# A change to a kernel

A Trainium2 kernel in Tile. Each change is traced through the code before it is run; then its result is given, and at the end why.

## The inputs

From the reference program:

~~~python
D_MODEL = 1024
BATCH = 1
SEQ = 256
DEPTH = 1
POOL_WIDTH = D_MODEL // 2
POOL_WINDOWS = (2, 4, 8, 16)
N_POOL_GROUPS = len(POOL_WINDOWS)
POOL_GROUP = POOL_WIDTH // N_POOL_GROUPS
N_HEADS = 8
HEAD_DIM = 64
ATTN_WIDTH = N_HEADS * HEAD_DIM
MOBA_BLOCK = 256
MOBA_TOPK = 3
Q_CHUNK = 32
D_FF = 4 * D_MODEL
N_BRANCHES = 2
IN_WIDTH = POOL_WIDTH + 3 * ATTN_WIDTH + N_BRANCHES * D_MODEL
EPS = 1e-6
NEG = -1e30
kernel_name = "hybrid_pool_moba_gated_block"
_drawn_inputs = setup_inputs
def setup_inputs(seed: int = 0) -> dict:
    key = jax.random.key(seed)
    ks = jax.random.split(key, 16)
    f32 = jnp.float32
    def nrm(k, shape, fan_in):
        return jax.random.normal(k, shape, f32) * (fan_in ** -0.5)
    def gain(k, shape):
        return 1.0 + 0.02 * jax.random.normal(k, shape, f32)
    L = DEPTH
    return {
        "x": jax.random.normal(ks[0], (BATCH, SEQ, D_MODEL), f32),
        "norm_mix_pre": gain(ks[1], (L, D_MODEL)),
        "w_in": nrm(ks[2], (L, D_MODEL, IN_WIDTH), D_MODEL),
        "b_gate": 0.01 * jax.random.normal(ks[3], (L, N_BRANCHES * D_MODEL), f32),
        "pool_w": nrm(ks[4], (L, N_POOL_GROUPS, POOL_GROUP, POOL_GROUP), POOL_GROUP),
        "pool_scale": gain(ks[5], (L, POOL_WIDTH)),
        "w_branch_pool": nrm(ks[6], (L, POOL_WIDTH, D_MODEL), POOL_WIDTH),
        "w_branch_attn": nrm(ks[7], (L, ATTN_WIDTH, D_MODEL), ATTN_WIDTH),
        "w_out": nrm(ks[8], (L, D_MODEL, D_MODEL), D_MODEL),
        "norm_mix_post": gain(ks[9], (L, D_MODEL)),
        "norm_mlp_pre": gain(ks[10], (L, D_MODEL)),
        "w_up": nrm(ks[11], (L, D_MODEL, D_FF), D_MODEL),
        "w_down": nrm(ks[12], (L, D_FF, D_MODEL), D_FF),
        "norm_mlp_post": gain(ks[13], (L, D_MODEL)),
    }
def setup_inputs(seed=0):
    import zlib
    import numpy as np
    out = dict(_drawn_inputs(seed))
    spreads = {}
    factors = {'norm_mix_pre': 3.095,
     'b_gate': 23.742,
     'pool_scale': 10.784,
     'norm_mix_post': 10.387,
     'norm_mlp_pre': 44.023,
     'norm_mlp_post': 54.194}
    for name, (base, spread) in spreads.items():
        noise = np.random.default_rng([zlib.crc32(name.encode()), seed]).standard_normal(out[name].shape)
        drawn = base * np.exp(spread * noise) if base else spread * noise
        out[name] = __import__('jax').numpy.asarray(drawn.astype(out[name].dtype))
    for name, factor in factors.items():
        out[name] = (out[name] * factor).astype(out[name].dtype)
    return out
~~~

## The kernel

This version passes the check below.

~~~python
from contextlib import ExitStack
import concourse.bass as bass
import concourse.tile as tile
from concourse import mybir
from concourse.masks import make_identity
from concourse._compat import with_exitstack
F32 = mybir.dt.float32
F32R = mybir.dt.float32r
BF16 = mybir.dt.bfloat16
AF = mybir.ActivationFunctionType
ALU = mybir.AluOpType
AX = mybir.AxisListType
ENG = mybir.EngineType
P = 128
D = 1024
S = 256
NT = S // P
KD = D // P
H = 8
DH = 64
PW = 512
AW = 512
NG = 4
DFF = 4096
EPS = 1e-6
QSCALE = DH ** -0.5
MASKED = -1e33
@with_exitstack
def hybrid_block(ctx: ExitStack, tc: tile.TileContext, x, norm_mix_pre, w_in, b_gate, pool_w, pool_scale,
                 w_branch_pool, w_branch_attn, w_out, norm_mix_post, norm_mlp_pre, w_up, w_down,
                 norm_mlp_post, out):
    nc = tc.nc
    ctx.enter_context(tc.manual_schedule(engines={ENG.PE, ENG.Activation, ENG.DVE, ENG.SP, ENG.Pool}))
    const = ctx.enter_context(tc.tile_pool(name="const", bufs=1))
    act = ctx.enter_context(tc.tile_pool(name="act", bufs=1))
    wraw = ctx.enter_context(tc.tile_pool(name="wraw", bufs=3))
    wspl = ctx.enter_context(tc.tile_pool(name="wspl", bufs=4))
    junk = ctx.enter_context(tc.tile_pool(name="junk", bufs=1))
    small = ctx.enter_context(tc.tile_pool(name="small", bufs=2))
    psum = ctx.enter_context(tc.tile_pool(name="psum", bufs=8, space=bass.MemoryType.PSUM))
    def bank(name):
        return psum.tile([P, 512], F32, tag="bank", name=name)
    mix = ExitStack()
    mixer = mix.enter_context(tc.tile_pool(name="mixer", bufs=1))
    fill = nc.const_aps.tensor(1.0, [P, P], BF16)
    busy = bank("busy")
    def keep_busy(n):
        for _ in range(n):
            nc.tensor.matmul(busy[:, 0:P], fill, fill, start=True, stop=True)
    keep_busy(24)
    eps = const.tile([P, 1], F32, name="eps")
    nc.vector.memset(eps, EPS)
    warm = const.tile([P, 1], F32, name="warm")
    nc.scalar.activation(warm, eps, AF.Sqrt)
    ident = const.tile([P, P], F32, name="ident")
    make_identity(nc, ident)
    class Block:
        def __init__(self, w, k0, nk, c0, n, name, by=None):
            self.w, self.k0, self.nk, self.c0, self.n, self.name, self.by = w, k0, nk, c0, n, name, by or nk
        def load(self, k=0):
            if k == 0:
                self.raw = wraw.tile([P, self.nk, self.n], F32, tag="raw", name=self.name + "_r")
            r0 = (self.k0 + k) * P
            nc.sync.dma_start(self.raw[:, k:k + self.by, :], self.w[
                r0:r0 + self.by * P, self.c0:self.c0 + self.n].rearrange("(k p) c -> p k c", p=P))
        def allot(self):
            self.hi = wspl.tile([P, self.nk, self.n], F32R, tag="hi", name=self.name + "_h")
            self.lo = wspl.tile([P, self.nk, self.n], F32R, tag="lo", name=self.name + "_l")
        def split_hi(self, k=0):
            s = slice(k, k + self.by)
            nc.scalar.activation(self.hi[:, s, :], self.raw[:, s, :], AF.Copy)
        def split_lo(self, eng, k=0, c=slice(None)):
            s = slice(k, k + self.by)
            eng.tensor_tensor(self.lo[:, s, c], self.raw[:, s, c], self.hi[:, s, c].bitcast(F32), ALU.subtract)
        def split(self, shared):
            self.allot()
            for k in range(0, self.nk, self.by):
                self.split_piece(k, shared)
        def split_piece(self, k, shared):
            self.split_hi(k)
            if shared:
                self.share_lo(k)
            else:
                self.split_lo(nc.vector, k)
        def share_lo(self, k):
            cut = self.n * 11 // 16
            self.split_lo(nc.vector, k, slice(0, cut))
            self.split_lo(nc.gpsimd, k, slice(cut, self.n))
        def load_all(self):
            for k in range(0, self.nk, self.by):
                self.load(k)
    NCH = DFF // 512
    order = []
    def group(w, c0, n, rows, name, by=None):
        nk = 2048 // n
        g = [Block(w, k0, nk, c0, n, f"{name}_{k0}", by) for k0 in range(rows.start, rows.stop, nk)]
        order.extend(g)
        return g
    all_k = range(0, KD)
    bv = [Block(w_in[0], k0, 4, PW + 2 * AW, 512, f"v_{k0}", by=1) for k0 in (0, 4)]
    bq = group(w_in[0], PW, 512, all_k, "q", by=2)
    bk = group(w_in[0], PW + AW, 512, all_k, "k")
    bp = group(w_in[0], 0, 512, all_k, "p")
    bg = [group(w_in[0], PW + 3 * AW + 512 * i, 512, all_k, f"g{i}") for i in range(4)]
    bb = [group(w[0], c * 512, 512, range(0, 4), f"b{n}{c}")
          for c in range(2) for n, w in (("p", w_branch_pool), ("a", w_branch_attn))]
    bo = group(w_out[0], 0, D, all_k, "o")
    bu, bd = [None] * NCH, [None] * NCH
    for j in (0, 1):
        bu[j] = group(w_up[0], j * 512, 512, all_k, f"up{j}")
    for j in range(NCH):
        bd[j] = group(w_down[0], 0, D, range(4 * j, 4 * j + 4), f"dn{j}")
        if j + 2 < NCH:
            bu[j + 2] = group(w_up[0], (j + 2) * 512, 512, all_k, f"up{j + 2}")
    done = [0, 0]
    shared = [b for g in bb + bg[0:3] + [bq, bp, bo, bu[0], bu[1]] for b in g]
    def load_next():
        if done[0] < len(order):
            order[done[0]].load_all()
            done[0] += 1
    def next_block():
        done[1] += 1
        return order[done[1] - 1]
    def split_next(n=1):
        for _ in range(n):
            if done[1] < len(order):
                b = next_block()
                b.split(b in shared)
                load_next()
    x_sb = act.tile([P, NT, D], F32, name="x_sb")
    def load_x(t, n):
        c = slice(n * 512, (n + 1) * 512)
        nc.sync.dma_start(x_sb[:, t, c], x[0, t * P:(t + 1) * P, c])
    class Columns:
        def __init__(self, name, parts, tag):
            self.name, self.parts = name, parts
            self.n = sum(n for _, n in parts)
            self.row = mixer.tile([self.n, P], F32, tag=tag, name=name + "_row")
            self.col = const.tile([P, self.n], F32, name=name + "_col")
        def load(self):
            at = 0
            for src, n in self.parts:
                nc.sync.dma_start(self.row[at:at + n, :], src[0].rearrange("(k p) -> k p", p=P))
                at += n
        def turn(self):
            ps = bank(self.name + "_ps")
            nc.tensor.transpose(ps[:, 0:self.n], self.row, ident[0:self.n, 0:self.n])
            nc.vector.tensor_copy(self.col, ps[:, 0:self.n])
        def __getitem__(self, k):
            return self.col[:, k:k + 1]
    g_mix = Columns("g_mix", [(norm_mix_pre, KD)], "oTh")
    others = Columns("others", [(norm_mlp_pre, KD), (pool_scale, NG), (b_gate, 16)], "oTl")
    G_MLP, P_SCALE, B_GATE = 0, KD, KD + NG
    def load_v(k):
        bv[k // 4].load(k % 4)
    load_x(0, 0)
    g_mix.load()
    load_v(0)
    load_v(1)
    load_x(1, 0)
    load_v(2)
    load_x(0, 1)
    load_v(3)
    load_x(1, 1)
    for k in range(4, KD):
        load_v(k)
    load_next()
    others.load()
    dist = const.tile([P, 384], F32, name="dist")
    nc.gpsimd.iota(dist[:, 0:256], pattern=[[1, 256]], base=-P, channel_multiplier=-1,
                   allow_small_or_imprecise_dtypes=True)
    nc.gpsimd.iota(dist[:, 256:384], pattern=[[1, P]], base=0, channel_multiplier=-1,
                   allow_small_or_imprecise_dtypes=True)
    nc.gpsimd.affine_select(out=dist[:, 0:256], in_=dist[:, 0:256], compare_op=ALU.is_ge, fill=MASKED,
                            base=P, pattern=[[-1, 256]], channel_multiplier=1)
    nc.gpsimd.affine_select(out=dist[:, 256:384], in_=dist[:, 256:384], compare_op=ALU.is_ge, fill=MASKED,
                            base=0, pattern=[[-1, P]], channel_multiplier=1)
    def mm3(ps, whl, rhl, start, stop, last=0):
        (wh, wl), (rh, rl) = whl, rhl
        second, third = ((wh, rl), (wl, rh)) if last == 0 else ((wl, rh), (wh, rl))
        nc.tensor.matmul(ps, wh, rh, start=start, stop=False, skip_group_check=True)
        nc.tensor.matmul(ps, *second, start=False, stop=False, skip_group_check=True)
        nc.tensor.matmul(ps, *third, start=False, stop=stop, skip_group_check=True)
    def mm3_wide(pss, xhl, whl, start, stop):
        (xh, xl), (wh, wl) = xhl, whl
        for n, ps in enumerate(pss):
            c = slice(n * 512, (n + 1) * 512)
            nc.tensor.matmul(ps, xh, wh[:, c], start=start, stop=False, skip_group_check=True)
            nc.tensor.matmul(ps, xh, wl[:, c], start=False, stop=False, skip_group_check=True)
        for n, ps in enumerate(pss):
            c = slice(n * 512, (n + 1) * 512)
            nc.tensor.matmul(ps, xl, wh[:, c], start=False, stop=stop, skip_group_check=True)
    def tokens(hl, k, t):
        c = slice(t * P, (t + 1) * P)
        return hl[0][:, k, c], hl[1][:, k, c]
    def wide(blocks, k):
        b = blocks[k // 2]
        return b.hi[:, k % 2, :], b.lo[:, k % 2, :]
    def narrow(blocks, k, c=slice(0, 512)):
        b = blocks[k // 4]
        return b.hi[:, k % 4, c], b.lo[:, k % 4, c]
    def placed(pool, blocks, tag, name, at, room=128):
        t = pool.tile([P, blocks * S + room], F32R, tag=tag, name=name)
        return t[:, at:at + blocks * S].rearrange("p (k s) -> p k s", k=blocks)
    def two(ps):
        return ps.rearrange("p (n s) -> p n s", n=2)
    def halves():
        return [(n, slice(n * 512, (n + 1) * 512)) for n in range(2)]
    def sumsq_act(src, ss, scale=1.0):
        o = junk.tile([P, 512], BF16, name="scr_a")[:, 0:src.shape[1]]
        nc.scalar.activation(o, src, AF.Square, scale=scale, accum_out=ss)
    def sumsq_dve(src, ss):
        o = junk.tile([P, 512], BF16, name="scr_v")[:, 0:src.shape[1]]
        nc.vector.scalar_tensor_tensor(o, src, 1.0, src, op0=ALU.mult, op1=ALU.mult, accum_out=ss)
    def sumsq(src, ss):
        sumsq_act(src[:, 0:512], ss[:, 0:1])
        sumsq_act(src[:, 512:768], ss[:, 1:2])
        sumsq_dve(src[:, 768:D], ss[:, 2:3])
    def rstd(ss, rr):
        m = small.tile([P, 1], F32, name="m")
        nc.vector.tensor_scalar(m, ss[:, 0:1], ss[:, 1:2], ss[:, 2:3], op0=ALU.add, op1=ALU.add)
        yield
        sq = small.tile([P, 1], F32, name="sq")
        nc.scalar.activation(sq, m, AF.Sqrt, bias=eps, scale=1.0 / D)
        v = small.tile([P, 1], F32, name="v")
        nc.vector.tensor_scalar(v, m, -0.5 / D, -0.5 * EPS, op0=ALU.mult, op1=ALU.add)
        yield
        r = small.tile([P, 1], F32, name="r")
        nc.vector.reciprocal(r, sq)
        a = small.tile([P, 1], F32, name="nwt")
        nc.vector.scalar_tensor_tensor(a, r, r, v, op0=ALU.mult, op1=ALU.mult)
        nc.vector.scalar_tensor_tensor(rr, a, 1.5, r, op0=ALU.add, op1=ALU.mult)
        yield
    def run(chain):
        for _ in chain:
            pass
    def turn(src, k4, name):
        ps = bank(name)
        for j in range(4):
            nc.tensor.transpose(ps[:, j * P:(j + 1) * P], src[:, (4 * k4 + j) * P:(4 * k4 + j + 1) * P], ident)
        return ps
    def scaled_parts(hl, k, t, ps, gain):
        c = slice(t * P, (t + 1) * P)
        v = ps[:, (k % 4) * P:(k % 4 + 1) * P]
        hi, lo = hl[0][:, k, c], hl[1][:, k, c]
        nc.scalar.activation(hi, v, AF.Copy, scale=gain)
        nc.vector.scalar_tensor_tensor(lo, v, gain, hi.bitcast(F32), op0=ALU.mult, op1=ALU.subtract)
    crossed = [0, 4, 1, 5, 2, 6, 3, 7]
    def turned_parts(hl, t, ps, g):
        for k in crossed:
            scaled_parts(hl, k, t, ps[k // 4], g(k))
    def parts(hi, lo, v):
        nc.scalar.activation(hi, v, AF.Copy)
        nc.vector.tensor_tensor(lo, v, hi.bitcast(F32), ALU.subtract)
    v_sb = mixer.tile([P, NT, AW], F32, name="v_sb")
    u = tuple(placed(act, KD, f"uT_{i}", f"u{i}", 112) for i in "hl")
    rr = [const.tile([P, 1], F32, name=f"rr{t}") for t in range(NT)]
    def norm_x(t):
        ss = small.tile([P, 3], F32, name="ss")
        sumsq(x_sb[:, t, :], ss)
        yield
        yield from rstd(ss, rr[t])
    def u_parts(k, t):
        scaled_parts(u, k, t, xT[t, k // 4], g_mix[k])
    vps = [bank(f"v_ps{t}") for t in range(NT)]
    def v_rows(t, k, last=0):
        mm3(vps[t], tokens(u, k, t), narrow(bv, k), k == 0, k == KD - 1, last)
    for b in bv:
        b.allot()
    xT = {}
    def turn_x(t, n):
        xT[t, n] = turn(x_sb[:, t, :], n, f"x_ps{t}{n}")
    def split_v(k):
        bv[k // 4].split_piece(k % 4, True)
    g_mix.turn()
    turn_x(0, 0)
    keep_busy(9)
    nc.vector.tensor_copy(bv[0].hi[:, 0, :], bv[0].raw[:, 0, :])
    u_parts(0, 0)
    bv[0].share_lo(0)
    v_rows(0, 0, last=1)
    u_parts(1, 0)
    turn_x(1, 0)
    split_v(1)
    v_rows(0, 1)
    u_parts(0, 1)
    v_rows(1, 0)
    turn_x(0, 1)
    u_parts(1, 1)
    v_rows(1, 1)
    for k in range(2, KD):
        if k == 3:
            turn_x(1, 1)
        split_v(k)
        for t in range(NT):
            u_parts(k, t)
            v_rows(t, k)
        if k == 3:
            load_next()
    for b in bq:
        b.allot()
    bq[0].split_piece(0, True)
    done[1] += 2
    bq[0].split_piece(2, True)
    bq[1].split_piece(0, True)
    bq[1].split_piece(2, True)
    load_next()
    load_next()
    others.turn()
    pw = const.tile([P, NG, P], F32, name="pw")
    nc.sync.dma_start(pw, pool_w[0].rearrange("g c d -> c g d"))
    spread = mixer.tile([P, S], F32, tag="pt0", name="spread")
    rrow = const.tile([P, S], F32, name="rrow")
    def norms_x():
        chains = [norm_x(t) for t in range(NT)]
        for c in chains:
            next(c)
        bk[0].allot()
        bk[0].split_hi()
        for _ in range(3):
            for c in chains:
                next(c)
        for t in range(NT):
            nc.vector.tensor_scalar(spread[:, t * P:(t + 1) * P], ident, 0.0, rr[t], op0=ALU.mult, op1=ALU.add)
        bk[0].split_lo(nc.vector)
        done[1] += 1
        load_next()
    def evac_v():
        for t in range(NT):
            nc.scalar.activation(v_sb[:, t, :], vps[t], AF.Copy, scale=rr[t])
    def turn_factors():
        rps = bank("rr_ps")
        for t in range(NT):
            nc.tensor.transpose(rps[:, t * P:(t + 1) * P], spread[:, t * P:(t + 1) * P], ident)
        nc.vector.tensor_copy(rrow, rps[:, 0:S])
    def by_token(dst, ps):
        nc.vector.tensor_tensor(dst, two(ps), rrow[:, None, :].to_broadcast([P, 2, S]), ALU.mult)
    prob = mixer.tile([P, H, 384], F32, tag="prob", name="prob")
    def fill_slopes(heads, eng):
        for h in heads:
            eng.tensor_scalar(prob[:, h, :], dist, 2.0 ** (-8.0 * (h + 1) / H), None, op0=ALU.mult)
    def feature(ps, j, blocks, f, k):
        mm3(ps[:, j * S:(j + 1) * S], narrow(blocks, k, slice(f * P, (f + 1) * P)), (u[0][:, k, :], u[1][:, k, :]),
            k == 0, k == KD - 1)
    def features(blocks, f2, evac, name, ahead=2, early=None):
        ps = bank(f"{name}_ps{f2}")
        for j in range(2):
            for k in range(KD):
                feature(ps, j, blocks, 2 * f2 + j, k)
        if early:
            early(2 * f2, ps)
        if f2 == 0:
            split_next(ahead)
        if evac:
            evac(2 * f2, ps)
        return ps
    stacked = mixer.tile([P, 2 * H * S + 32], F32R, tag="sg", name="stacked")
    k2, q2 = (stacked[:, a:a + H * S].rearrange("p (h s) -> p h s", h=H) for a in (0, H * S + 16))
    ql = [placed(mixer, 4, "q_yh", "ql0", 16), placed(mixer, 4, "pt2", "ql1", 16, room=64)]
    own = [slice(i * DH, (i + 1) * DH) for i in range(2)]
    def zero_ql():
        for f in range(2):
            for i in range(2):
                nc.gpsimd.memset(ql[f][own[1 - i], i:i + 3:2, :].bitcast(F32), 0.0)
    def evac_q(f, ps):
        v = two(ps)
        for i in range(2):
            hs = slice(2 * f + i, 2 * f + i + 3, 2)
            r, other = own[i], own[1 - i]
            nc.scalar.activation(q2[r, hs, :], v[r], AF.Copy, scale=QSCALE)
            nc.gpsimd.dma_start(q2[other, hs, :], q2[r, hs, :])
            nc.vector.scalar_tensor_tensor(ql[f // 2][r, i:i + 3:2, :], v[r], QSCALE, q2[r, hs, :].bitcast(F32),
                                           op0=ALU.mult, op1=ALU.subtract)
    def evac_k(f, ps):
        v = mixer.tile([P, 2, S], F32, tag=("pt1", "k_yl")[f // 2], name=f"k{f}")
        by_token(v, ps)
        for i in range(2):
            hs = slice(2 * f + i, 2 * f + i + 3, 2)
            r, other = own[i], own[1 - i]
            nc.scalar.activation(k2[r, hs, :], v[r], AF.Copy)
            nc.vector.tensor_tensor(k2[other, hs, :], v[r], k2[r, hs, :].bitcast(F32), ALU.subtract)
    zero_ql()
    norms_x()
    fill_slopes(range(4), nc.gpsimd)
    qps = [bank(f"q_ps{f2}") for f2 in range(2)]
    for k in range(KD):
        for f2 in range(2):
            feature(qps[f2], 0, bq, 2 * f2, k)
    split_next()
    evac_v()
    for f2 in range(2):
        for k in range(KD):
            feature(qps[f2], 1, bq, 2 * f2 + 1, k)
        evac_q(2 * f2, qps[f2])
    turn_factors()
    fill_slopes(range(4, H), nc.gpsimd)
    features(bk, 0, None, "k", early=evac_k)
    k_ps1 = features(bk, 1, None, "k")
    nmax = mixer.tile([P, H, 2], F32, name="nmax")
    ssum = mixer.tile([P, 2, H], F32, name="ssum")
    rsum = mixer.tile([P, 2, H], F32, name="rsum")
    spans = ((1, 0, 256), (0, 256, 384))
    def scores(hp):
        pss = [bank(f"s_ps{2 * hp + i}") for i in range(2)]
        for i in range(2):
            h = 2 * hp + i
            for t in (1, 0):
                c, o = slice(t * P, (t + 1) * P), pss[i][:, (1 - t) * S:(2 - t) * S]
                nc.tensor.matmul(o, q2[:, h, c], k2[:, h, :], start=True, stop=False, skip_group_check=True)
                nc.tensor.matmul(o, ql[h // 4][:, h % 4, c], k2[:, h, :], start=False, stop=True, skip_group_check=True)
        for i in range(2):
            h = 2 * hp + i
            for t, a, b in spans:
                nc.vector.scalar_tensor_tensor(prob[:, h, a:b], pss[i][:, a:b], rr[t], prob[:, h, a:b],
                                               op0=ALU.mult, op1=ALU.add)
        hs = slice(2 * hp, 2 * hp + 2)
        for t, a, b in spans:
            nc.vector.tensor_reduce(nmax[:, hs, t], prob[:, hs, a:b], axis=AX.X, op=ALU.max, negate=True)
        for h in range(2 * hp, 2 * hp + 2):
            for t, a, b in spans:
                nc.scalar.activation(prob[:, h, a:b], prob[:, h, a:b], AF.Exp, bias=nmax[:, h, t:t + 1],
                                     accum_out=ssum[:, t, h:h + 1])
    pTs = {}
    def turn_probs(hp):
        for h in range(2 * hp, 2 * hp + 2):
            pp = bank(f"t_ps{h}")
            nc.tensor.transpose(pp[:, 0:P], prob[:, h, 256:384], ident)
            nc.tensor.transpose(pp[:, P:2 * P], prob[:, h, 0:P], ident)
            nc.tensor.transpose(pp[:, 2 * P:3 * P], prob[:, h, P:2 * P], ident)
            pTs[h] = mixer.tile([P, 384], F32, tag="pT", name=f"pT{h}", bufs=4)
            nc.scalar.activation(pTs[h], pp[:, 0:384], AF.Copy)
    def attend(po, hp):
        for h in range(2 * hp, 2 * hp + 2):
            c = slice(h * DH, (h + 1) * DH)
            nc.tensor.matmul(po[0][:, c], pTs[h][:, 0:P], v_sb[:, 0, c], start=True, stop=True, skip_group_check=True)
            nc.tensor.matmul(po[1][:, c], pTs[h][:, P:2 * P], v_sb[:, 0, c], start=True, stop=False,
                             skip_group_check=True)
            nc.tensor.matmul(po[1][:, c], pTs[h][:, 2 * P:3 * P], v_sb[:, 1, c], start=False, stop=True,
                             skip_group_check=True)
    o_sb = mixer.tile([P, NT, AW], F32, name="o_sb")
    oT = tuple(mixer.tile([P, 4, S], F32R, tag=f"oT{i}", name=f"oT{i}") for i in "hl")
    def attended(po):
        nc.vector.reciprocal(rsum, ssum)
        for t in range(NT):
            nc.vector.tensor_tensor(o_sb[:, t, :].rearrange("p (h d) -> p h d", h=H),
                                    po[t].rearrange("p (h d) -> p h d", h=H),
                                    rsum[:, t, :, None].to_broadcast([P, H, DH]), ALU.mult)
    def turn_attended():
        for t in range(NT):
            c = slice(t * P, (t + 1) * P)
            ps = turn(o_sb[:, t, :], 0, f"ot_ps{t}")
            parts(oT[0][:, :, c], oT[1][:, :, c], ps.rearrange("p (f s) -> p f s", f=4))
    PAD = 16
    pt = []
    def pool_rows():
        i = len(pt)
        pt.append(mixer.tile([P, NG, PAD + S], F32, tag=f"pt{i}", name=f"pt{i}"))
        nc.gpsimd.memset(pt[i][:, :, 0:PAD], 0.0)
    pool_rows()
    pool_rows()
    rc = const.tile([P, NG, PAD], F32, name="rc")
    nc.gpsimd.iota(rc, pattern=[[0, NG], [1, PAD]], base=1, channel_multiplier=0, allow_small_or_imprecise_dtypes=True)
    for g in range(NG):
        nc.gpsimd.tensor_scalar(rc[:, g, :], rc[:, g, :], float(2 << g), None, op0=ALU.min)
    def evac_p(f, ps):
        by_token(pt[0][:, f:f + 2, PAD:], ps)
    yT = []
    def pool(g):
        src, dst, sh = pt[0 if g == 0 else 1 + (g + 1) % 2], pt[1 + g % 2], 1 << g
        nc.vector.tensor_tensor(dst[:, g:, PAD:], src[:, g:, PAD:], src[:, g:, PAD - sh:PAD + S - sh], ALU.add)
        y = dst[:, g, :]
        nc.vector.tensor_tensor(y[:, PAD:2 * PAD], y[:, PAD:2 * PAD], rc[:, g, :], ALU.mult)
        nc.vector.tensor_tensor(y[:, PAD:2 * PAD], y[:, PAD:2 * PAD], pt[0][:, g, PAD:2 * PAD], ALU.subtract)
        nc.vector.scalar_tensor_tensor(y[:, 2 * PAD:], y[:, 2 * PAD:], 1.0 / (2 << g), pt[0][:, g, 2 * PAD:],
                                       op0=ALU.mult, op1=ALU.subtract)
        yT.append(y[:, PAD:])
    yp = []
    def split_pool():
        parts(pws[0], pws[1], pw)
        for g in range(NG):
            nc.scalar.activation(ys[0][:, g, :], yT[g], AF.Copy)
            nc.gpsimd.tensor_tensor(ys[1][:, g, :], yT[g], ys[0][:, g, :].bitcast(F32), ALU.subtract)
    def pool_project(g2):
        if not yp:
            yp.extend(placed(mixer, NG, t, t[2:], a) for t, a in (("q_yh", 0), ("k_yl", 16)))
        ps = bank(f"y_ps{g2}")
        for j in range(2):
            g = 2 * g2 + j
            mm3(ps[:, j * S:(j + 1) * S], (pws[0][:, g, :], pws[1][:, g, :]), (ys[0][:, g, :], ys[1][:, g, :]),
                True, True)
        for j in range(2):
            g = 2 * g2 + j
            v, sc = ps[:, j * S:(j + 1) * S], others[P_SCALE + g]
            nc.scalar.activation(yp[0][:, g, :], v, AF.Copy, scale=sc)
            nc.vector.scalar_tensor_tensor(yp[1][:, g, :], v, sc, yp[0][:, g, :].bitcast(F32),
                                           op0=ALU.mult, op1=ALU.subtract)
    def begin_split():
        b = next_block()
        b.allot()
        b.split_hi()
        def end():
            b.split_lo(nc.vector)
            load_next()
        return end
    def gates(i, f2):
        def evac(f, ps):
            c = 4 * i + f
            for j in range(2):
                nc.scalar.activation(sg[:, c + j, :], sg[:, c + j, :], AF.Sigmoid, bias=others[B_GATE + c + j])
        def early(f, ps):
            by_token(sg[:, 4 * i + f:4 * i + f + 2, :], ps)
            if (i, f2) == (3, 1):
                begin_split()()
        features(bg[i], f2, evac, f"g{i}", early=early)
    nc.scalar.activation(warm, eps, AF.Exp)
    scores(0)
    scores(1)
    evac_k(2, k_ps1)
    features(bp, 0, None, "p", early=evac_p)
    po = [bank(f"o_ps{t}") for t in range(NT)]
    turn_probs(0)
    features(bp, 1, evac_p, "p")
    turn_probs(1)
    scores(2)
    scores(3)
    pool_rows()
    sg = mixer.tile([P, 16, S], F32, tag="sg", name="sg")
    nc.vector.reciprocal(rc, rc)
    pool(0)
    pool(1)
    gates(0, 0)
    attend(po, 0)
    attend(po, 1)
    gates(0, 1)
    pool(2)
    pool(3)
    turn_probs(2)
    turn_probs(3)
    gates(1, 0)
    attend(po, 2)
    attend(po, 3)
    attended(po)
    ys_pws = mixer.tile([P, 2, NG, S + P], F32R, tag="prob", name="ys_pws")
    ys = [ys_pws[:, i, :, 0:S] for i in range(2)]
    pws = [ys_pws[:, i, :, S:S + P] for i in range(2)]
    gates(1, 1)
    turn_attended()
    split_pool()
    gates(2, 0)
    pool_project(0)
    gates(2, 1)
    pool_project(1)
    def broadcast(src, name):
        t = const.tile([P, D], F32, name=name)
        nc.sync.dma_start(t, bass.AP(tensor=src.tensor, offset=src.offset, ap=[[0, P], [1, D]]))
        return t
    g_mix_post = broadcast(norm_mix_post[0], "g_mix_post")
    g_mlp_post = broadcast(norm_mlp_post[0], "g_mlp_post")
    gates(3, 0)
    gates(3, 1)
    nc.scalar.activation(warm, eps, AF.Sqrt)
    m = tuple(placed(act, KD, f"uT_{i}", f"m{i}", 0) for i in "hl")
    for c in range(2):
        for f2 in range(2):
            f = 4 * c + 2 * f2
            pp, pa = bank(f"bp_ps{f}"), bank(f"ba_ps{f}")
            sp, sa = sg[:, f:f + 2, :], sg[:, 8 + f:10 + f, :]
            end_split = begin_split()
            for ps, w, y, g in ((pp, bb[2 * c], yp, sp), (pa, bb[2 * c + 1], oT, sa)):
                for j in range(2):
                    cs = slice((2 * f2 + j) * P, (2 * f2 + j + 1) * P)
                    for k in range(4):
                        mm3(ps[:, j * S:(j + 1) * S], narrow(w, k, cs), (y[0][:, k, :], y[1][:, k, :]), k == 0, k == 3)
                nc.vector.tensor_tensor(g, two(ps), g, ALU.mult)
                if ps is pp and (c, f2) == (1, 1):
                    end_split()
                    end_split = begin_split()
            nc.vector.tensor_tensor(sp, sp, sa, ALU.add)
            mh, ml = (x[:, f:f + 2, :] for x in m)
            nc.scalar.activation(mh, sp, AF.Copy)
            end_split()
            nc.vector.tensor_tensor(ml, sp, mh.bitcast(F32), ALU.subtract)
    mix.close()
    work = ctx.enter_context(tc.tile_pool(name="work", bufs=2))
    h_sb = work.tile([P, NT, D], F32, name="h_sb", bufs=1)
    u2 = tuple(work.tile([P, KD, S], F32R, name=f"u2{i}", bufs=1) for i in "hl")
    work.tile([P, 16], F32, name="gap", bufs=1)
    def gained(dst, ps, g, c):
        nc.vector.tensor_tensor(dst[:, c], ps, g[:, c], ALU.mult)
    def out_proj(t, ks, pss, n=None):
        for k in ks:
            if n is None:
                mm3_wide(pss, tokens(m, k, t), wide(bo, k), k == 0, k == KD - 1)
            else:
                h, l = wide(bo, k)
                c = slice(n * 512, (n + 1) * 512)
                mm3(pss[n], tokens(m, k, t), (h[:, c], l[:, c]), k == 0, k == KD - 1)
    def resid(t, pss, meanwhile=None):
        h = h_sb[:, t, :]
        ss = small.tile([P, 3], F32, name="ss")
        rr = small.tile([P, 1], F32, name="rr")
        nc.gpsimd.memset(ss[:, 2:3], 0.0)
        sumsq_act(pss[0], ss[:, 0:1])
        gained(h, pss[0], g_mix_post, slice(0, 512))
        sumsq_act(pss[1], ss[:, 1:2])
        chain = rstd(ss, rr)
        next(chain)
        next(chain)
        gained(h, pss[1], g_mix_post, slice(512, D))
        if meanwhile:
            meanwhile()
        run(chain)
        for n, c in halves():
            nc.vector.scalar_tensor_tensor(h[:, c], h[:, c], rr, x_sb[:, t, c], op0=ALU.mult, op1=ALU.add)
    def split_on_pool():
        b = next_block()
        b.allot()
        b.split_hi()
        b.split_lo(nc.gpsimd)
        load_next()
    r2 = [const.tile([P, 1], F32, name=f"r2_{t}") for t in range(NT)]
    def row_factor(t):
        ss = small.tile([P, 3], F32, name="ss")
        rr = small.tile([P, 1], F32, name="rr")
        sumsq(h_sb[:, t, :], ss)
        run(rstd(ss, rr))
        nc.vector.tensor_tensor(r2[t], rr, rr, ALU.mult)
    def up_parts(j):
        return tuple(work.tile([P, 4, S], F32R, tag=f"a{i}", name=f"a{i}{j}") for i in "hl")
    def squared_relu(ps, name):
        r = work.tile([P, 512], F32, tag="relu", name="relu" + name)
        nc.scalar.activation(r, ps, AF.Relu)
        a = work.tile([P, 512], F32, tag="a", name="a" + name)
        nc.vector.tensor_tensor(a, ps, r, ALU.mult)
        return a
    a0 = up_parts(0)
    def up_tokens(t, ks, ps):
        for k in ks:
            mm3(ps, tokens(u2, k, t), narrow(bu[0], k), k == 0, k == 7)
    def up_turned(t, a):
        ps = turn(a, 0, f"ut_ps{t}")
        c = slice(t * P, (t + 1) * P)
        parts(a0[0][:, :, c], a0[1][:, :, c], ps.rearrange("p (f s) -> p f s", f=4))
    def up_half(j, f2, a):
        ps = bank(f"up_ps{j}_{f2}")
        for i in range(2):
            cs = slice((2 * f2 + i) * P, (2 * f2 + i + 1) * P)
            for k in range(KD):
                mm3(ps[:, i * S:(i + 1) * S], narrow(bu[j], k, cs), (u2[0][:, k, :], u2[1][:, k, :]),
                    k == 0, k == KD - 1)
        if f2 == 0:
            split_next(2)
        q = two(squared_relu(ps, f"{j}_{f2}"))
        parts(a[0][:, 2 * f2:2 * f2 + 2, :], a[1][:, 2 * f2:2 * f2 + 2, :], q)
    po = [[bank(f"wo_ps{t}{n}") for n in range(2)] for t in range(NT)]
    def g_mlp(k):
        return others[G_MLP + k]
    out_proj(0, range(KD), po[0])
    resid(0, po[0])
    out_proj(1, range(4), po[1])
    split_next()
    split_on_pool()
    hT = [turn(h_sb[:, 0, :], k4, f"h_ps0{k4}") for k4 in range(2)]
    turned_parts(u2, 0, hT, g_mlp)
    out_proj(1, range(4, KD - 2), po[1])
    for n in range(2):
        out_proj(1, range(KD - 2, KD), po[1], n)
    resid(1, po[1], split_on_pool)
    p0 = bank("up_ps0_0")
    up_tokens(0, range(KD - 2), p0)
    hT = [turn(h_sb[:, 1, :], 0, "h_ps10")]
    up_tokens(0, range(KD - 2, KD - 1), p0)
    hT.append(turn(h_sb[:, 1, :], 1, "h_ps11"))
    up_tokens(0, range(KD - 1, KD), p0)
    turned_parts(u2, 1, hT, g_mlp)
    at = squared_relu(p0, "0_0")
    p1 = bank("up_ps0_1")
    up_tokens(1, crossed, p1)
    split_next()
    up_turned(0, at)
    row_factor(0)
    at = squared_relu(p1, "0_1")
    a1 = up_parts(1)
    up_half(1, 0, a1)
    up_turned(1, at)
    row_factor(1)
    up_half(1, 1, a1)
    pd = [[bank(f"d_ps{t}{n}") for n in range(2)] for t in range(NT)]
    o_out = work.tile([P, NT, D], F32, name="o_out", bufs=1)
    def finish(t):
        o = o_out[:, t, :]
        ss = small.tile([P, 3], F32, name="ss")
        rr = small.tile([P, 1], F32, name="rr")
        def gain(a, b):
            nc.vector.scalar_tensor_tensor(o[:, a:b], pd[t][a // 512][:, a % 512:a % 512 + b - a], r2[t],
                                           g_mlp_post[:, a:b], op0=ALU.mult, op1=ALU.mult)
        nc.gpsimd.memset(ss[:, 2:3], 0.0)
        sumsq_act(pd[t][0], ss[:, 0:1], r2[t])
        gain(0, 512)
        sumsq_act(pd[t][1], ss[:, 1:2], r2[t])
        chain = rstd(ss, rr)
        next(chain)
        next(chain)
        gain(512, 768)
        nc.scalar.activation(o[:, 768:D], pd[t][1][:, 256:512], AF.Copy, scale=r2[t])
        nc.gpsimd.tensor_tensor(o[:, 768:D], o[:, 768:D], g_mlp_post[:, 768:D], ALU.mult)
        run(chain)
        for a, b in ((0, 384), (384, 768), (768, D)):
            nc.vector.scalar_tensor_tensor(o[:, a:b], o[:, a:b], rr, h_sb[:, t, a:b], op0=ALU.mult, op1=ALU.add)
            nc.sync.dma_start(out[0, t * P:(t + 1) * P, a:b], o[:, a:b])
    prev, nxt = a0, a1
    for j in range(NCH):
        last = j == NCH - 1
        for t, k in [(t, k) for t in range(NT) for k in range(4)]:
            if last and t == NT - 1:
                continue
            mm3_wide(pd[t], tokens(prev, k, t), wide(bd[j], k), j == 0 and k == 0, last and k == 3)
        split_next(2)
        if last:
            break
        if j + 2 < NCH:
            a = up_parts(j + 2)
            up_half(j + 2, 0, a)
            up_half(j + 2, 1, a)
        else:
            a = None
        prev, nxt = nxt, a
    finish(0)
    for n, c in halves():
        for k in range(4):
            h, l = wide(bd[-1], k)
            mm3(pd[1][n], tokens(prev, k, 1), (h[:, c], l[:, c]), False, k == 3)
    finish(1)
_INS = ["x", "norm_mix_pre", "w_in", "b_gate", "pool_w", "pool_scale", "w_branch_pool", "w_branch_attn", "w_out",
        "norm_mix_post", "norm_mlp_pre", "w_up", "w_down", "norm_mlp_post"]
_OUTS = [((1, S, D), "float32")]
def kernel(**inputs):
    import numpy as _np
    import concourse.bacc as _bacc
    import concourse.tile as _tile
    from concourse import mybir as _mybir
    from concourse.bass_utils import run_bass_kernel_spmd as _run
    nc = _bacc.Bacc("TRN2", target_bir_lowering=False, num_devices=1)
    arrays, args = {}, []
    for name in _INS:
        a = _np.ascontiguousarray(inputs[name])
        arrays[f"in_{name}_dram"] = a
        args.append(nc.dram_tensor(f"in_{name}_dram", a.shape, _mybir.dt.from_np(a.dtype), kind="ExternalInput").ap())
    for i, (shape, dtype) in enumerate(_OUTS):
        dt = _mybir.dt.from_np(_np.dtype(dtype))
        args.append(nc.dram_tensor(f"out_{i}_dram", shape, dt, kind="ExternalOutput").ap())
    with _tile.TileContext(nc) as tc:
        hybrid_block(tc, *args)
    r = _run(nc, [arrays], core_ids=[0])
    got = tuple(r.results[0][f"out_{i}_dram"] for i in range(len(_OUTS)))
    return got[0]
~~~

## The check

Each version is built for the chip and then run in the instruction-level simulator with its race detector on. The run must end, and the outputs must be finite and agree with the reference within bounds. A version can fail by a data race, a semaphore race, a deadlock, NaN or inf, wrong values, a read of memory that it has not written, or a refusal by the build. The simulator fills memory that was never written with NaN and refuses most reads of bytes that still belong to an earlier tile. Tile gives a tile its slot at its first write; tiles of one tag take their slots in the order in which the code first writes them, while other ready work may be reordered; a deadlock over slots is found when the kernel is built.

## Change 1, to the kernel above

~~~diff
--- before.py
+++ after.py
@@ -708,6 +708,32 @@
         for a, b in ((0, 384), (384, 768), (768, D)):
             nc.vector.scalar_tensor_tensor(o[:, a:b], o[:, a:b], rr, h_sb[:, t, a:b], op0=ALU.mult, op1=ALU.add)
             nc.sync.dma_start(out[0, t * P:(t + 1) * P, a:b], o[:, a:b])
+    def finish_last(t):
+        o = o_out[:, t, :]
+        ss = small.tile([P, 3], F32, name="ss")
+        r2n = work.tile([P, 1], F32, name="r2n", bufs=1)
+        nc.vector.tensor_scalar(r2n, r2[t], -0.5 * D ** 0.5, None, op0=ALU.mult)
+        eps_sum = work.tile([P, 1], F32, name="eps_sum", bufs=1)
+        nc.vector.memset(eps_sum, D * EPS)
+        rest = small.tile([P, 1], F32, name="v")
+        for i, (a, b) in enumerate(last_pieces):
+            ps = pd[t][a // 512][:, a % 512:a % 512 + b - a]
+            sumsq_act(ps, ss[:, i:i + 1], r2[t])
+            nc.vector.scalar_tensor_tensor(o[:, a:b], ps, r2n, g_mlp_post[:, a:b], op0=ALU.mult, op1=ALU.mult)
+            if i == 1:
+                nc.vector.tensor_scalar(rest, ss[:, 0:1], ss[:, 1:2], eps_sum, op0=ALU.add, op1=ALU.add)
+        m = small.tile([P, 1], F32, name="m")
+        nc.vector.tensor_tensor(m, ss[:, 2:3], rest, ALU.add)
+        r = small.tile([P, 1], F32, name="r")
+        nc.gpsimd.tensor_scalar(r, m, -0.5, None, op0=ALU.pow)
+        a = small.tile([P, 1], F32, name="nwt")
+        nc.vector.scalar_tensor_tensor(a, r, r, m, op0=ALU.mult, op1=ALU.mult)
+        rr = small.tile([P, 1], F32, name="rr")
+        nc.vector.scalar_tensor_tensor(rr, a, -3.0, r, op0=ALU.add, op1=ALU.mult)
+        for a, b in ((0, 512), (512, D)):
+            nc.vector.scalar_tensor_tensor(o[:, a:b], o[:, a:b], rr, h_sb[:, t, a:b], op0=ALU.mult, op1=ALU.add)
+            nc.sync.dma_start(out[0, t * P:(t + 1) * P, a:b], o[:, a:b])
+    last_pieces = ((0, 512), (512, 768), (768, D))
     prev, nxt = a0, a1
     for j in range(NCH):
         last = j == NCH - 1
@@ -726,11 +752,11 @@
             a = None
         prev, nxt = nxt, a
     finish(0)
-    for n, c in halves():
+    for a, b in last_pieces:
         for k in range(4):
             h, l = wide(bd[-1], k)
-            mm3(pd[1][n], tokens(prev, k, 1), (h[:, c], l[:, c]), False, k == 3)
-    finish(1)
+            mm3(pd[1][a // 512][:, a % 512:a % 512 + b - a], tokens(prev, k, 1), (h[:, a:b], l[:, a:b]), False, k == 3)
+    finish_last(1)
 _INS = ["x", "norm_mix_pre", "w_in", "b_gate", "pool_w", "pool_scale", "w_branch_pool", "w_branch_attn", "w_out",
         "norm_mix_post", "norm_mlp_pre", "w_up", "w_down", "norm_mlp_post"]
 _OUTS = [((1, S, D), "float32")]
~~~

### Trace

1. The hunks, in order.
   - Hunk 1 adds `finish_last(t)`. It uses `small` tags ss, v, m, r, nwt and rr (two slots each), new `work` tiles `r2n` and `eps_sum` ([P,1] F32, bufs=1), PSUM banks `pd[t][0]` and `pd[t][1]`, `o_out`, `h_sb`, `g_mlp_post`, `r2[t]` and the output DRAM. It also adds `last_pieces`.
   - Hunk 2 changes the last token tile's matmuls from two 512-wide pieces to widths 512, 256 and 256, and replaces `finish(1)` by `finish_last(1)`.

2. Names. `finish_last` reads `last_pieces`, which is bound after the def but well before the call `finish_last(1)`. The name `a` is an integer in the first loop, then the nwt tile, then an integer again in the last loop. The tile's only use, in `scalar_tensor_tensor(rr, a, -3.0, ...)`, comes before the rebinding. `m` inside the function is local, so the outer tuple `m` is not disturbed. Names close.

3. Matmul columns. The pieces map as follows.
   - (0,512): `pd[1][0][:, 0:512]`, with `h[:, 0:512]`.
   - (512,768): `pd[1][1][:, 0:256]`, since 512 % 512 = 0 and the width is 256.
   - (768,1024): `pd[1][1][:, 256:512]`, since 768 % 512 = 256.

   `wide(bd[-1], k)` gives `bd[-1][k//2].hi[:, k%2, :]`, 1024 columns wide, for k = 0..3, so every rhs slice is in bounds. `tokens(prev, k, 1)` selects columns 128:256 of the last up tile, as before.

4. Does a half-bank piece accumulate properly? The bits for `pd[1][0]` and `pd[1][1]` were cleared and set by `mm3_wide(..., j == 0 and k == 0, ...)` for t=1 at j=0, each over all 512 columns. In j=7 t=1 is skipped, and the new calls pass start=False. A matmul without the first flag adds wherever the bit is set, element by element, as the Trainium skill's PSUM page says. Columns 0:256 and 256:512 both have bits set, and no start=True comes in between, so each of the 1024 outputs gets 4 × 3 more products exactly once. The stop flag on the first half does not affect the second: that page says the last flag has no observable effect, and the calls carry `skip_group_check=True`. At k=0, k=1 and k=3 the split differs from the old version only in width.

5. Could ScalarE read `pd[1][1][:, 0:256]` while TensorE still writes `pd[1][1][:, 256:512]`? That would be a same-bank, same-quadrant collision even at disjoint columns. In the code all twelve mm3 calls precede `finish_last(1)`, and the framework serializes same-bank pairs on two engines within one tensor, by bank rather than by column. The reader of the first half therefore waits for the third piece's last matmul. The same tracker orders ScalarE's Square of piece 2 against VectorE's read of piece 1 or 2 in `pd[1][1]`. This costs overlap but leaves no unordered pair.

6. The first loop by hand.
   - i=0: `sumsq_act(ps, ss[:, 0:1], r2[1])` sums (r2·f)² over 512 columns. VectorE writes `o[:, 0:512] = ps * r2n * g_mlp_post`.
   - i=1: the source is 256 wide and `scr_a` is sliced to 256. ss column 1 is written, then `rest = ss0 + ss1 + eps_sum`.
   - i=2: ss column 2 and `o[:, 768:1024]` are written.

   All three ss columns are written before they are read. The memset of column 2 in `finish` is not needed here because the third Square writes it. `r2[1]` was written in `row_factor(1)`; `eps_sum` and `r2n` are written at the top. `g_mlp_post` was loaded through `broadcast`. Each VectorE instruction has one PSUM tensor and one SBUF tensor. The `rest` instruction has two pointer scalars, both F32.

7. Algebra, with S the sum of squares and D = 1024.
   - `r2n = r2 * (-0.5 * 32) = -16 r2`.
   - `rest + ss2 = S + D*EPS`, called M. Here `m` is M.
   - `r ≈ M^-0.5`, `a = r*r*M ≈ 1`, `rr = (a - 3) * r ≈ -2 M^-0.5`. A Newton step would be r(3 - a)/2, so rr is exactly -2 times the refined value.
   - o·rr = (-16)(-2) r2·f·g·M^-0.5 = 32·r2·f·g/sqrt(S + D·EPS) = r2·f·g/sqrt(S/D + EPS).

   The old path gave the same: sq = sqrt(S/D + EPS), v = -0.5(S/D + EPS), and rr = (1.5 + r²v)·r. The signs cancel and the factor is right. The Newton step also removes first-order error of `pow`.

8. Is `nc.gpsimd.tensor_scalar(r, m, -0.5, None, op0=ALU.pow)` legal? `m` and `r` are SBUF F32 [P,1], so GpSimd touches no PSUM, and the form (an immediate, None, op0) matches `rc`'s `min` line. The Trainium skill does not say whether `pow` is available on GpSimd, so this remains the least supported operand. The base M is a sum of squares plus 1024·1e-6 = 0.001024, so it is strictly positive: no NaN and no infinity from a zero base.

9. Cross-engine order around `m`, `r` and `a`. VectorE writes `m`, GpSimd reads it and writes `r`, VectorE reads `r`. All are tracked tiles, so semaphores are generated. Same-engine chains on VectorE (`m` after `rest`, `rr` after `a`) are tracked dependencies too.

10. Slots. Tag v's two slots were last used by `finish(0)` and `row_factor(1)`. `rest` takes the older one, whose reader has been issued earlier. ss, m, r, nwt and rr each take one slot in `finish_last`, again with all older accessors earlier in the code. Tag sq is not used. No tile made here waits for a release that comes after its own first write. If the tag came from the variable name instead, `rest` would get its own slots and nothing would wait.

11. Space. `work` holds h_sb 8192, u2 16384, gap 64, the split up tiles 16384, relu 4096, a 4096 and o_out 8192 = 57408 bytes; the two new tiles add 64, giving 57472. The rest (const 13920, act 25600, wraw 24576, wspl 65536, junk 2048, small 448) is 132128. The total is 189600, well under about 212992, and below the mixer phase's total of about 205920. Space closes.

12. The output loop. The pieces (0,512) and (512,1024) cover all of `o`. Each multiplies in place, adds `h_sb[:, 1, a:b]`, and stores to rows 128:256. Columns 768:1024 of `o` now come from one VectorE instruction in the first loop, so the old ScalarE and GpSimd pair is not needed. `finish(0)` used `o_out[:, 0]` and different DRAM rows, so nothing overlaps.

13. Weighing. Values, coverage, slots and space close. The riskiest new access is the split bank `pd[1][1]`, closed by the code order of the matmuls before `finish_last(1)` together with bank-level serialization. What remains is the legality of `pow` on GpSimd, where nothing printed argues against it. The forecast is a pass, with a build refusal as the runner-up.

Verdict before the run: it passes the check (chance of passing: 88 in 100).

### Result

The version was refused by the build.

~~~text
AssertionError: tensor_scalar on nc.gpsimd: op0=pow and op1=bypass must each be one of bypass, add, subtract, mult, max, min, is_equal, is_gt, is_ge, is_le, is_lt, the Pool engine's TENSOR_SCALAR op set (neuron-cc: NCC_IXCG966 "Instruction engine check failed (Pool)"; a bit-vector op pair is a Vector-engine-only form there, NCC_IBIR766). not_equal and the bit-vector ops run on nc.vector.tensor_scalar; divide, pow, mod and abs_max on neither engine's tensor_scalar
  line 779, in kernel: hybrid_block(tc, *args)
  line 759, in hybrid_block: finish_last(1)
  line 728, in finish_last: nc.gpsimd.tensor_scalar(r, m, -0.5, None, op0=ALU.pow)
~~~

## Trying a fix

The message rejects `nc.gpsimd.tensor_scalar(r, m, -0.5, None, op0=ALU.pow)`, line 728, reached from `finish_last(1)`, line 759. Its op0 is pow; the None op1 is reported as bypass. Bypass is in the listed Pool set, pow is not, and the message puts pow on neither engine's `tensor_scalar`, so a move to `nc.vector` fails too. Step 8 checked the operands and leaned on the `min` line of `rc`, but `min` is listed. The other printed Pool uses of `tensor_scalar` are that `min` and the `mult` in `fill_slopes`, both listed. A repair must supply `r` near 1/sqrt(m). `rstd` already does so with a ScalarE Sqrt and a VectorE `reciprocal`; `m` already holds S + D*EPS, so neither scale nor bias is needed, and the later Newton lines stay.

~~~diff
--- before.py
+++ after.py
@@ -726,5 +726,7 @@
         nc.vector.tensor_tensor(m, ss[:, 2:3], rest, ALU.add)
         r = small.tile([P, 1], F32, name="r")
-        nc.gpsimd.tensor_scalar(r, m, -0.5, None, op0=ALU.pow)
+        sq = small.tile([P, 1], F32, name="sq")
+        nc.scalar.activation(sq, m, AF.Sqrt)
+        nc.vector.reciprocal(r, sq)
         a = small.tile([P, 1], F32, name="nwt")
         nc.vector.scalar_tensor_tensor(a, r, r, m, op0=ALU.mult, op1=ALU.mult)
~~~

The refused operation is gone, and both replacements have printed precedents. With a = r*r*m near 1, rr = (a - 3)*r stays near -2/sqrt(m), which cancels the factor -16 in `r2n` to 32. Tag `sq` already has two slots, whose earlier readers precede this use, so no space is added. The remaining risk is a later fault hidden by the refusal, chiefly in the split matmul columns; a pass is likelier. Chance of passing: 90 in 100.

The patched version passed the check.

The run confirms that the Pool `pow` was the only bar to the build, and that the split columns and the new Newton arithmetic stay within the check's bounds; the patched version was not run on a chip. The patch cures the fault. It gives up the one-instruction seed on Pool for a ScalarE `Sqrt` and a VectorE `reciprocal`, and keeps the rest.

## Why change 1 failed

The deciding rule is the set of ALU operations that the engine's `tensor_scalar` permits, and it comes from the message: dtype, memory and values play no part. Before the change these lines did not exist; `finish(1)` took the same quantity through `rstd`, with a ScalarE `Sqrt` and a VectorE `reciprocal`, so no power was asked of any engine's `tensor_scalar`.

On a chip. The build refuses this version, so no program exists and nothing reaches a chip.

The trace in hindsight. Step 8 left the deciding question open. It said, truly, that the form "matches `rc`'s `min` line". Only the argument shape matches there; the operation differs, and the operation is what the build tests. The step itself called `pow` "the least supported operand", then turned to the base of the power, which is a question of values. Step 13 made that open question into "nothing printed argues against it" and a chance of 88.

The printed kernel gave a warning, though no proof: its Pool arithmetic uses `min`, `mult` and `subtract`, `pow` appears nowhere, and `rstd` gets the same quantity on other engines. The list itself had to be known.

Step 6 is wrong that "Each VectorE instruction has one PSUM tensor and one SBUF tensor": the `rest` instruction reads only `ss` and `eps_sum`, both in SBUF. Recounted, the factor 32 of step 7 holds, and the patched version keeps it.

To carry over. When a change brings an ALU operation that the kernel has not used on that engine's instruction, check the operation against the set permitted for that instruction on that engine; a neighbouring call of the same form with another `op0` shows nothing about the new operation.
